# A change to a kernel

A Trainium2 kernel in raw Bass. Each change is traced through the code before it is run; then its result is given, and at the end why.

## The inputs

From the reference program:

~~~python
D_MODEL = 1024
BATCH = 1
SEQ = 1024
DEPTH = 1
DEC_BATCH = 8
DEC_SEQ = 8
PAST_LEN = 1024
PAGE_SIZE = 128
D_MIX = D_MODEL
HEAD_DIM = 64
H_GLA = (3 * D_MIX) // (8 * HEAD_DIM)
GLA_DK = HEAD_DIM // 2
GLA_DV = HEAD_DIM
GLA_LR = 16
GLA_GATE_NORM = 16.0
GLA_CHUNK = 64
GLA_W = H_GLA * GLA_DV
POOL_WIDTH = D_MIX // 4
POOL_WINDOWS = (2, 4, 8, 16)
POOL_GROUP = POOL_WIDTH // 4
POOL_HIST = 16 - 1
H_FOX = (3 * D_MIX) // (8 * HEAD_DIM)
FOX_W = H_FOX * HEAD_DIM
Q_BLOCK = 128
N_META = 16
EPS = 1e-6
SPLIT_SIZES = (H_GLA * GLA_DK, H_GLA * GLA_DK, GLA_W, GLA_LR, GLA_W,
               POOL_WIDTH, POOL_WIDTH,
               FOX_W, FOX_W, FOX_W, H_FOX, FOX_W)
D_IN = sum(SPLIT_SIZES)
SPLIT_IDX = tuple(sum(SPLIT_SIZES[:i + 1]) for i in range(len(SPLIT_SIZES) - 1))
kernel_name = "hymba_gla_pool_fox_step"
_drawn_inputs = setup_inputs
def setup_inputs(seed: int = 0) -> dict:
    key = jax.random.key(seed)
    ks = jax.random.split(key, 24)
    n_pages = PAST_LEN // PAGE_SIZE
    n_used = DEC_BATCH * n_pages
    n_phys = (n_used * 5) // 4
    nrm = jax.random.normal
    page_table = jax.random.permutation(ks[0], n_phys)[:n_used].reshape(DEC_BATCH, n_pages).astype(jnp.int32)
    fox_bias_base = jnp.linspace(1.0, 4.0, H_FOX)[None, :]
    return {
        "x_prompt": nrm(ks[1], (BATCH, SEQ, D_MODEL), jnp.float32),
        "x_sample": nrm(ks[2], (DEC_BATCH, DEC_SEQ, D_MODEL), jnp.float32),
        "cache_fox_k": nrm(ks[3], (DEPTH, n_phys, PAGE_SIZE, H_FOX, HEAD_DIM), jnp.float32),
        "cache_fox_v": nrm(ks[4], (DEPTH, n_phys, PAGE_SIZE, H_FOX, HEAD_DIM), jnp.float32),
        "cache_fox_logf": jax.nn.log_sigmoid(2.0 + 0.5 * nrm(ks[5], (DEPTH, n_phys, PAGE_SIZE, H_FOX), jnp.float32)),
        "state_gla": 0.5 * nrm(ks[6], (DEPTH, DEC_BATCH, H_GLA, GLA_DK, GLA_DV), jnp.float32),
        "state_pool": nrm(ks[7], (DEPTH, DEC_BATCH, POOL_HIST, POOL_WIDTH), jnp.float32),
        "page_table": page_table,
        "meta_tokens": nrm(ks[8], (N_META, D_MODEL), jnp.float32),
        "norm_pre": 1.0 + 0.05 * nrm(ks[9], (DEPTH, D_MODEL), jnp.float32),
        "norm_post": 1.0 + 0.05 * nrm(ks[10], (DEPTH, D_MODEL), jnp.float32),
        "w_in": nrm(ks[11], (DEPTH, D_MODEL, D_IN), jnp.float32) * D_MODEL ** -0.5,
        "gla_w_up": nrm(ks[12], (DEPTH, GLA_LR, H_GLA * GLA_DK), jnp.float32) * GLA_LR ** -0.5,
        "gla_b_gate": 0.1 * nrm(ks[13], (DEPTH, H_GLA * GLA_DK), jnp.float32),
        "gla_norm": 1.0 + 0.05 * nrm(ks[14], (DEPTH, GLA_DV), jnp.float32),
        "pool_w": nrm(ks[15], (DEPTH, 4, POOL_GROUP, POOL_GROUP), jnp.float32) * POOL_GROUP ** -0.5,
        "pool_scale": 1.0 + 0.1 * nrm(ks[16], (DEPTH, POOL_WIDTH), jnp.float32),
        "fox_b_f": fox_bias_base + 0.3 * nrm(ks[17], (DEPTH, H_FOX), jnp.float32),
        "w_out": nrm(ks[18], (DEPTH, D_MIX, D_MODEL), jnp.float32) * D_MIX ** -0.5,
    }
def setup_inputs(seed=0):
    import zlib
    import numpy as np
    out = dict(_drawn_inputs(seed))
    spreads = {}
    factors = {'cache_fox_logf': 3.956}
    for name, (base, spread) in spreads.items():
        noise = np.random.default_rng([zlib.crc32(name.encode()), seed]).standard_normal(out[name].shape)
        drawn = base * np.exp(spread * noise) if base else spread * noise
        out[name] = __import__('jax').numpy.asarray(drawn.astype(out[name].dtype))
    for name, factor in factors.items():
        out[name] = (out[name] * factor).astype(out[name].dtype)
    return out
~~~

## The kernel

This version passes the check below. Parts that the changes do not touch are left out, as marked.

~~~python
from contextlib import ExitStack
import concourse.bass as bass
from concourse import mybir
F32 = mybir.dt.float32
F32R = mybir.dt.float32r
BF16 = mybir.dt.bfloat16
I32 = mybir.dt.int32
ALU = mybir.AluOpType
ACT = mybir.ActivationFunctionType
AX = mybir.AxisListType
P = 128
D = 1024
KT = D // P
SEQ, NMETA = 1024, 16
NB, TS = 8, 8
LP = NMETA + SEQ
NS = NB * TS
NT = LP + NS
TH = NT // 3
NTILE = SEQ // P
H, HD = 6, 64
DK, DV = 32, 64
LR = 16
PAGE, NPAGE = 128, 8
PAST = PAGE * NPAGE
HIST = 15
CH = 64
# ... lines 28 to 50 left out
GBLOCKS = [(NMETA + P * j, P) for j in range(NTILE)] + [(LP, NS), (0, NMETA)]
PIECES = [(NMETA, SLOT), (NMETA + SLOT, SLOT), (NMETA + 2 * SLOT, NT - NMETA - 2 * SLOT)]
def side_jobs():
    s = {c: [] for c in range(NCHUNK)}
    s[0] = [("gate", g, t) for g in range(2) for t in range(3)]
    s[3] = [("logf_rows",), ("page_prefix",)]
    s[6] = [("nf_cols",)]
    s[4] = [("v_rows", b) for b in range(10)] + [("hist",), ("pool_last", 0)]
# ... lines 59 to 71 stand in the diff
    s[14] = [("k_rows", t) for t in range(9)]
    s[16] = [("fv_rows", t) for t in range(9)]
    return s
# ... lines 75 to 84 left out
SAMPLE_THIRDS = [(0, 344), (344, 688), (688, 1024)]
# ... lines 86 to 95 left out
        before = [(("s_probsT", b - 1, 0), 0.5), (("s_probsT", b - 1, 1), 0.6), (("s_attend", b - 1), 2.0),
                  (("s_outT", b - 1), 0.2)] if b else []
# ... lines 98 to 101 left out
def plan():
    steps = []
    def p1_cost(j, c):
        c0, c1 = p1_chunks(j)[c]
# ... lines 106 to 169 left out
RING = [k for c in range(NCHUNK) for k in SIDE[c]] + [k for t, k in PLAN if t == "R"]
RI = {k: i for i, k in enumerate(RING)}
# ... lines 172 to 183 left out
def build(nc, a, o):
    with ExitStack() as ctx:
        def sb(name, shape, dt=F32):
            return ctx.enter_context(nc.sbuf_tensor(name, shape, dt))
        def sem(name):
            return ctx.enter_context(nc.semaphore(name))
        YF = sb("YF", [P, 14 * NT])
        Y = YF[:, 0:8 * NT].rearrange("p (s t) -> p s t", t=NT)
        QK = YF[:, 8 * NT:14 * NT].rearrange("p (s t) -> p s t", t=NT)
        xrows = YF[:, 0:9 * D].rearrange("p (t n) -> p t n", n=D)
        VR = sb("VR", [P, 10, 384])
        ident = sb("ident", [P, P])
# ... lines 196 to 198 left out
        same_seq = sb("same_seq", [NS, NB])
# ... lines 200 to 225 left out
        head_of = small[:, 40:44]
        bfox = sb("bfox", [H, 1])
        w_up = sb("w_up", [LR, H * DK])
        ebend = sb("ebend", [P, 2, 25])
        gstate = sb("gstate", [P, 3, 2, DV])
# ... lines 231 to 244 left out
        _, kpage, pagesB, kT, sprob, q_diag, sprobT0, junk, n3, PT, acc, m3, rec = stage(
# ... lines 246 to 250 left out
        wol_a, _, yh0, yl0, yh1, yl1, xres, zout, woh, wol_b, gpost = stage(
# ... lines 252 to 255 left out
        wo_raw_a, _, wo_raw_b = stage(("wo_raw_a", [P, 6, D], F32), ("pad_b", [P, 6 * NT + 8 * D], F32),
# ... lines 257 to 260 left out
        E = RA[:, :].rearrange("p (s t) -> p s t", t=NT)
# ... lines 262 to 264 left out
        reset = Y[:, 7, :]
        ones_row = QK[0:NS, 5, 0:LP]
        logf, ftmp, fcum = QK[0:H, 0, :], QK[0:H, 1, :], QK[0:H, 2, :]
        page_lf = QK[0:NS, 3, 0:PAGE * H].rearrange("p (k h) -> p k h", h=H)
        page_F = QK[0:NS, 4, 0:PAGE * H].rearrange("p (h k) -> p h k", h=H)
        pv, psA, psB = Y[:, 5, :], Y[:, 6, :], Y[:, 7, :]
        hist_rows = Y[0:NB * HIST, 4, 0:256]
        HX = HIST + TS
        hx = [Y[:, 0, 192 * i:192 * i + NB * HX].rearrange("p (b t) -> p b t", b=NB) for i in range(2)]
        hA, hB = (Y[:, 0, 384 + 192 * i:384 + 192 * i + NB * HX].rearrange("p (b t) -> p b t", b=NB) for i in range(2))
# ... lines 275 to 284 stand in the diff
        xg = RA[:, 0:3 * D].rearrange("p (a k t) -> p a k t", a=3, k=KT)
        squares = RA[:, 3 * D:4 * D]
        rstd, refine = RA[:, 4 * D:4 * D + 9], RA[:, 4 * D + 9:4 * D + 18]
        sprobT = [sprobT0[:, :, :], RA[:, 5 * NT:5 * NT + 9 * 96].rearrange("p (g q) -> p g q", q=96)]
        v_new = q_odd[0:TS, :].rearrange("p (a n) -> p a n", a=2)
        s_rows = VR[0:96, 9, 0:P]
        nf_d = nc.dram_tensor("minus_F", [NB, H, PAST + TS], F32, kind="Internal").ap()
        nfp_d = nc.dram_tensor("minus_Fp", [H, LP], F32, kind="Internal").ap()
# ... lines 293 to 296 left out
        d_nf, d_fl, d_s0 = sem("d_nf"), sem("d_fl"), sem("d_s0")
        d_out = sem("d_out")
        d_pool_out, d_state_out, d_k_out = sem("d_pool_out"), sem("d_state_out"), sem("d_k_out")
# ... lines 300 to 312 left out
        ring_full = sem("ring_full")
# ... lines 314 to 323 left out
        acc_odd, acc_odd_dve = sem("acc_odd"), sem("acc_odd_dve")
        o_free, rec_done, y_fin = sem("o_free"), sem("rec_done"), sem("y_fin")
        page_scanned, fnew_done = sem("page_scanned"), sem("fnew_done")
# ... lines 327 to 332 stand in the diff
        qdiag_zero, qdiag_done = sem("qdiag_zero"), sem("qdiag_done")
        smax_done, sexp_done = sem("smax_done"), sem("sexp_done")
# ... lines 335 to 337 left out
        def place(key):
            i = RI[key]
# ... lines 340 to 352 left out
        def ring_ready(eng, key):
            eng.wait_ge(ring_full, RI[key] + 1)
            return bank(key)
        def freed(key):
            return place(key)[1]
        def drained(eng, key):
            _, free, before = place(key)
            eng.wait_ge(free, before + 1)
# ... lines 361 to 387 left out
        def head_rows(h):
            return slice(DK * (h % 4), DK * (h % 4) + DK)
        def group_rows(h):
            return slice(0, P) if h < 4 else slice(0, 64)
# ... lines 392 to 438 left out
        def _(sp):
# ... lines 440 to 460 left out
            for dst, src in ((bgate[:, 0:1], a["gla_b_gate"][0, 0:P].rearrange("(p a) -> p a", a=1)),
# ... lines 462 to 467 left out
                with nc.allow_non_contiguous_dma(reason="small vectors, one value per partition"):
                    sp.dma_start(dst, src).then_inc(d_const, 16)
            load_w(1)
            def outputs(c):
# ... lines 472 to 475 left out
                if c == 3:
# ... lines 477 to 479 left out
                    sp.dma_start(o["logf_p"][0, 0, P * NTILE:LP, :], logf_t[0:NMETA, NTILE, :]).then_inc(d_out, 16)
# ... lines 481 to 489 left out
                if c == 6:
                    sp.wait_ge(negF_done, 1)
                    sp.dma_start(nfp_d[:, :], ftmp[:, 0:LP]).then_inc(d_nfs, 16)
# ... lines 493 to 499 left out
                        sp.dma_start(o["pool_s"][0, b, HIST - TS:HIST, :],
                                     last_s[TS * b:TS * b + TS]).then_inc(d_pool_out, 16)
# ... lines 502 to 522 stand in the diff
                        store_rows("k", k_out, t, d_k_out)
                if c == 24:
                    sp.wait_ge(d_nfs, 16)
# ... lines 526 to 528 left out
                    for i in range(2):
                        sp.dma_start(nf_row[i], nfp_d[i:i + 1, :].to_broadcast([P, LP])).then_inc(d_nfp, 16)
# ... lines 531 to 534 left out
            def store_rows(which, src, t, done):
# ... lines 536 to 538 left out
                else:
                    sp.dma_start(dp[P * t:LP], src[0:NMETA, t, :]).then_inc(done, 16)
# ... lines 541 to 555 left out
            for b in range(NB):
                u = b % 2
                for g in range(NPAGE):
                    if b:
                        sp.wait_ge(ring_full, RI[("page_kT", b - 1, g // 4, 2)] + 1)
# ... lines 561 to 565 left out
                if b >= 2:
                    sp.wait_ge(ring_full, RI[("s_probsT", b - 2, 1)] + 1)
                for h in range(H):
                    r = 32 * (h // 2) + TS * (h % 2)
                    sp.dma_start(sprob[r:r + TS, u, :],
                                 nf_d[b, h:h + 1, :].to_broadcast([TS, PAST + TS])).then_inc(d_bias[u], 16)
# ... lines 572 to 575 left out
                sp.dma_start(v_new[:, u, :], VR[NMETA + TS * b:NMETA + TS * b + TS, NTILE, :]).then_inc(d_v[u], 16)
# ... lines 577 to 581 left out
            drained(sp, ("rows", 2))
            sp.dma_start(gpost[:, :], a["norm_post"][0:1, :].to_broadcast([P, D])).then_inc(d_post, 16)
            for n, t in enumerate(PROJ):
                m = P if t < NTILE else NS
                rows = slice(P * t, P * t + P)
                x, y = ((a["x_prompt"][0, rows], o["y_p"][0, rows]) if t < NTILE else
# ... lines 588 to 591 left out
                for half in range(2):
                    cols = slice(D // 2 * half, D // 2 * half + D // 2)
                    sp.wait_ge(y_done, 2 * n + half + 1)
# ... lines 595 to 601 stand in the diff
        def _(pool):
            g = pool
            n = [0]
            def link(ins):
                n[0] += 1
                ins.then_inc(pool_step, 1)
                g.wait_ge(pool_step, n[0])
            link(g.memset(wr[:, 0, :, LR:32], 0.0))
            g.memset(eps[:, :], EPS).then_inc(wz, 1)
            def keep(ap, pattern, base, mult, fill=0.0, op=ALU.is_ge, last=False):
# ... lines 612 to 712 left out
        def _(act):
            n = [0]
            def link(ins):
                n[0] += 1
                ins.then_inc(act_step, 1)
                act.wait_ge(act_step, n[0])
# ... lines 719 to 751 left out
            def drain(key):
                kind = key[0]
                if kind == "gate":
                    _, g, t = key
# ... lines 756 to 759 left out
                    act.activation(E[0:r, g, TH * t:TH * t + TH], src[0:r, 0:TH], ACT.Identity,
                                   bias=bgate[0:r, g:g + 1]).then_inc(freed(key), 1)
                elif kind == "logf_rows":
                    src = ring_ready(act, key)
                    act.activation(logf_t[:, 0:NTILE, :], src[:, 0:NTILE * H].rearrange("p (t h) -> p t h", h=H), ACT.Copy)
                    act.activation(logf_t[0:NMETA + NS, NTILE, :], src[0:NMETA + NS, NTILE * H:9 * H],
                                   ACT.Copy).then_inc(freed(key), 1)
                elif kind == "nf_cols":
                    src = ring_ready(act, key)
                    act.activation(nf_col[:, 0:NTILE, :], src[:, 0:NTILE * H].rearrange("p (t h) -> p t h", h=H), ACT.Copy)
                    act.activation(nf_col[0:NMETA, NTILE, :], src[0:NMETA, NTILE * H:9 * H],
                                   ACT.Copy).then_inc(freed(key), 1)
                elif kind == "v_rows":
# ... lines 773 to 775 left out
                    act.activation(VR[0:m, b, :], src[0:m, 0:384], ACT.Copy).then_inc(freed(key), 1)
                elif kind == "pool_last":
# ... lines 778 to 780 left out
                    act.activation(last_s[:, P * i:P * i + P], src[0:NS, P:2 * P], ACT.Copy).then_inc(freed(key), 1)
                elif kind == "pool":
                    _, i, q = key
# ... lines 784 to 787 left out
                    act.activation(Y[:, 3 + i, col:col + m], src[:, 0:m], ACT.Copy,
                                   scale=pscale[:, i:i + 1]).then_inc(freed(key), 1)
                elif kind == "kd_rows":
                    i = key[1]
                    src = ring_ready(act, key)
                    if i < 4:
                        act.activation(kd_rows[:, 2 * i:2 * i + 2, :],
                                       src[:, 0:384].rearrange("p (b n) -> p b n", b=2), ACT.Copy
                                       ).then_inc(freed(key), 1)
                    else:
                        act.activation(kd_rows[0:NS, 8, :], src[0:NS, 0:192], ACT.Copy)
                        act.activation(kd_meta, src[0:NMETA, 192:384], ACT.Copy).then_inc(freed(key), 1)
                elif kind == "out":
                    j = key[1]
                    src = ring_ready(act, key)
                    if j == 0:
                        act.wait_ge(d_pool_out, 16 * (NB + 1))
                    act.activation(Y[:, 0:3, NMETA + P * j:NMETA + P * j + P],
# ... lines 806 to 812 stand in the diff
                    src = ring_ready(act, key)
                    act.activation(E[:, 3 + i, col:col + m], src[:, 0:m], ACT.Ln, bias=eps[:, :]).then_inc(freed(key), 1)
                elif kind == "k_rows" or (kind == "fv_rows" and key[1] % 2 == 0):
                    t = key[1]
                    dst = k_out if kind == "k_rows" else VR
                    m = P if t < NTILE else NMETA + NS
                    src = ring_ready(act, key)
                    if key == ("k_rows", 0):
                        act.wait_ge(o_normed, 3)
                    act.activation(dst[0:m, t, :], src[0:m, 0:384], ACT.Copy).then_inc(freed(key), 1)
            def store(c):
                src = chunk_psum(c)
                done = in_free[c % 2]
                if c == C_LF:
                    act.wait_ge(in_full, c + 1)
                    act.activation(thirds(glr), src[0:LR], ACT.Copy)
                    act.activation(thirds(logf), src[32:32 + H], ACT.Copy).then_inc(done, 1)
                elif C_PV <= c < C_PV + 2:
# ... lines 831 to 835 left out
                    act.activation(thirds(pv), src, ACT.Copy).then_inc(done, 1)
                elif c == C_QKB:
                    act.wait_ge(in_full, c + 1)
                    act.activation(thirds(QK[0:64, 4, :]), src[64:P], ACT.Copy).then_inc(kb_moved, 1)
                elif C_FK <= c < C_FK + 3:
                    act.wait_ge(in_full, c + 1)
                    act.activation(thirds(QK[:, c - C_FK, :]), src, ACT.Copy).then_inc(done, 1)
# ... lines 843 to 849 stand in the diff
                    act.wait_ge(o_normed, 3)
                    if GATES.index(c) >= 2:
                        act.wait_ge(gated, GATES.index(c) - 1)
                    act.activation(thirds(gtmp[GATES.index(c) % 2]), src, ACT.Exp, scale=-1.0).then_inc(gexp_done, 1)
# ... lines 854 to 861 stand in the diff
                    act.wait_ge(zf_done, 1)
                    for t in range(3):
# ... lines 864 to 873 left out
                if c == 2:
                    act.wait_ge(b_done, 1)
                    for g, r in ((0, P), (1, 64)):
                        act.activation(E[0:r, g, :], E[0:r, 4 + g, :], ACT.Exp, scale=GATE)
                        act.activation(E[0:r, 2 + g, :], E[0:r, 4 + g, :], ACT.Exp, scale=-GATE).then_inc(e_done, 1)
                if c == 3:
                    act.wait_ge(kd_sub, 1)
                    for g, r in ((0, P), (1, 64)):
# ... lines 882 to 889 stand in the diff
                if c == 13:
                    for q in range(3):
                        drained(act, ("meansq", 2, q))
                    for i in range(3):
                        act.activation(E[:, 3 + i, NMETA:NT], E[:, 3 + i, NMETA:NT], ACT.Exp,
# ... lines 895 to 901 left out
            def softmax_exp(user):
                if user[0] == "P2":
                    unit = user[1:]
                    p, half, b = unit
                    _, n_, w = p2_shape(half, b)
                    s_ready(act, user)
                    if b == 0:
                        if p:
                            act.wait_ge(ring_full, RI[("sum", p - 1, half)] + 1)
# ... lines 911 to 928 left out
            def wo_high(k):
# ... lines 930 to 932 left out
                act.activation(woh[:, k, :], wo_raw[k], ACT.Copy).then_inc(wohi_done, 1)
# ... lines 934 to 943 left out
            for kind, key in PLAN:
# ... lines 945 to 954 left out
                elif key[0] == "page_kT":
                    _, b, i, p = key
# ... lines 957 to 968 left out
        def _(dve):
            n = [0]
            def link(ins):
                n[0] += 1
                ins.then_inc(dve_step, 1)
                dve.wait_ge(dve_step, n[0])
# ... lines 975 to 1003 left out
            def split_heads(j):
                c0, m = GBLOCKS[j]
                if j >= 2:
                    dve.wait_ge(ring_full, RI[("out", j - 2)] + 1)
# ... lines 1008 to 1012 left out
            def drain(key):
                kind = key[0]
                if kind == "page_prefix":
                    src = ring_ready(dve, key)
                    dve.wait_ge(page_scanned, H)
                    dve.scalar_tensor_tensor(out=page_F, in0=page_F, scalar=-1.0,
                                             in1=src[0:NS, 0:H, None].to_broadcast([NS, H, PAGE]),
                                             op0=ALU.mult, op1=ALU.subtract).then_inc(freed(key), 1)
                elif kind == "hist":
# ... lines 1022 to 1025 left out
                    ins.then_inc(freed(key), 1)
                elif kind == "state":
# ... lines 1028 to 1031 left out
                    if c == 0:
                        dve.tensor_copy(gstate[:, 0, 0, :], src[:, 0:DV])
                        dve.tensor_copy(gstate[0:64, 0, 1, :], src[0:64, DV:2 * DV]).then_inc(freed(key), 1)
                        return
                    drained(dve, ("state", c - 1))
# ... lines 1037 to 1040 left out
                    ins.then_inc(freed(key), 1)
                elif kind == "scores":
                    j = key[1]
                    src = ring_ready(dve, key)
                    for i in range(2):
                        r = slice(CH * i, CH * i + CH)
                        ins = dve.tensor_tensor(aT[r, j % 2, :, r], src[r, 0:384].rearrange("p (h t) -> p h t", h=H),
                                                causal[r, None, :].to_broadcast([CH, H, CH]), ALU.mult)
                    ins.then_inc(freed(key), 1)
                elif kind == "sample_scores":
# ... lines 1051 to 1073 stand in the diff
                done = in_free[c % 2]
                if C_GV <= c < C_GV + 3:
                    dve.wait_ge(in_full, c + 1)
                    dve.tensor_copy(thirds(Y[:, c - C_GV, :]), src).then_inc(done, 1)
                elif c == C_GKA:
                    dve.wait_ge(in_full, c + 1)
                    dve.wait_ge(kd_exp, 2)
                    dve.tensor_tensor(thirds(E[:, 2, :]), thirds(E[:, 2, :]), src, ALU.mult)
                    dve.tensor_tensor(thirds(E[:, 4, :]), thirds(E[:, 4, :]), src, ALU.mult).then_inc(done, 1)
                elif c == C_GQA:
                    dve.wait_ge(in_full, c + 1)
                    dve.scalar_tensor_tensor(out=thirds(E[:, 0, :]), in0=src, scalar=DK ** -0.5,
                                             in1=thirds(E[:, 0, :]), op0=ALU.mult, op1=ALU.mult).then_inc(done, 1)
                elif c == C_QKB:
# ... lines 1088 to 1092 left out
                    dve.scalar_tensor_tensor(out=thirds(E[0:64, 1, :]), in0=src[0:64], scalar=DK ** -0.5,
                                             in1=thirds(E[0:64, 1, :]), op0=ALU.mult, op1=ALU.mult).then_inc(done, 1)
                elif c in GATES:
                    g = gtmp[GATES.index(c) % 2]
                    dve.wait_ge(gexp_done, GATES.index(c) + 1)
                    if c < C_FG:
# ... lines 1099 to 1102 left out
                        for t in range(3):
                            c0, c1 = max(TH * t, NMETA), TH * t + TH
                            yt = Y[:, c - C_GG, c0:c1]
                            ins = dve.tensor_tensor(yt, yt, src[:, t, c0 - TH * t:], ALU.mult)
                    else:
                        y = Y[:, 5 + c - C_FG, :]
                        if c == C_FG:
                            dve.wait_ge(ring_full, RI[("fv_rows", 8)] + 1)
# ... lines 1111 to 1115 left out
                    dve.tensor_tensor(y, y, g if c >= C_FG else g[:, NMETA:NT], ALU.mult).then_inc(gated, 1)
            def pool_windows(i):
# ... lines 1118 to 1127 left out
                def add(dst, src, r, w):
# ... lines 1129 to 1152 left out
            def extra(c):
                if c == 0:
                    chunk_stored(dve, C_LF)
                    dve.wait_ge(d_const, 16 * 7)
                    dve.tensor_scalar(logf, logf, bfox[:, 0:1], None, ALU.add).then_inc(zf_done, 1)
# ... lines 1158 to 1177 left out
                if c == 2:
                    dve.wait_ge(e_done, 2)
                    for g, r in ((0, P), (1, 64)):
                        for s, e_, c0, c1, w in ((0, NMETA, 0, 1, NMETA), (NMETA, LP, 1, 17, CH), (LP, NT, 17, 25, TS)):
                            b = E[0:r, 4 + g, s:e_].rearrange("p (c t) -> p c t", t=w)
                            ins = dve.tensor_tensor(b, ebend[0:r, g, c0:c1, None].to_broadcast([r, c1 - c0, w]), b,
# ... lines 1184 to 1186 left out
                    for h in range(H):
                        dve.tensor_tensor_scan(page_F[:, h, :], ones_row[:, 0:PAGE], page_lf[:, :, h], 0.0,
                                               ALU.mult, ALU.add).then_inc(page_scanned, 1)
                if c == 3:
                    dve.wait_ge(consts_set, 3)
# ... lines 1192 to 1203 stand in the diff
                    pool_windows(c - C_PV)
                if c == C_PV + 1:
                    dve.wait_ge(d_fl, 16)
                    fs = f_sum[:, :].rearrange("h (b t) -> h b t", t=TS)
                    dve.tensor_tensor(fs, f_last[:, :, None].to_broadcast([H, NB, TS]), fs, ALU.subtract
                                      ).then_inc(fnew_done, 1)
                if c == 13:
                    dve.wait_ge(orstd_done, 3)
                    for i in range(3):
                        y = Y[:, i, NMETA:NT]
                        dve.scalar_tensor_tensor(out=y, in0=y, scalar=gnorm[:, 0:1], in1=E[:, 3 + i, NMETA:NT],
                                                 op0=ALU.mult, op1=ALU.mult).then_inc(o_normed, 1)
# ... lines 1216 to 1231 left out
            def row_max(user):
                _, p, j, c = user
                c0, c1 = p1_chunks(j)[c]
# ... lines 1235 to 1245 left out
            def split_max(p):
# ... lines 1247 to 1250 left out
                cols = n3[:, :, :].rearrange("p j (i c) -> p j i c", i=2)
# ... lines 1252 to 1278 left out
            for kind, key in PLAN:
# ... lines 1280 to 1297 left out
                if key[0] == "sum":
                    _, p, half = key
# ... lines 1300 to 1307 left out
                elif key[0] == "s_scores":
                    _, b, i = key
                    u = b % 2
                    c0, c1 = SAMPLE_THIRDS[i]
# ... lines 1312 to 1323 left out
                elif key[0] == "s_probsT":
                    _, b, part = key
# ... lines 1326 to 1340 left out
                elif key[0] == "s_outT":
                    src = ring_ready(dve, key)
                    c0 = LP + TS * key[1]
# ... lines 1344 to 1350 left out
        def _(pe):
# ... lines 1352 to 1371 left out
            def project_in(c):
# ... lines 1373 to 1381 left out
                for t in range(3):
                    if c == 0:
                        x_low_done(pe, (3, 6, 8)[t])
                    cols = slice(TH * t, TH * t + TH)
# ... lines 1386 to 1401 left out
            def side(key):
                kind = key[0]
                out = ring_take(pe, key)
                if kind == "gate":
                    _, g, t = key
# ... lines 1407 to 1445 left out
                elif kind == "pool":
                    _, i, q = key
# ... lines 1448 to 1462 left out
                elif kind == "state":
                    c = key[1]
                    b, r0, m = (9, 0, NMETA) if c == 0 else ((c - 1) // 2, CH * ((c - 1) % 2), CH)
                    if c == 0:
                        drained(pe, ("kd_rows", 4))
                        drained(pe, ("kd_rows", 3))
                        drained(pe, ("v_rows", 9))
                        drained(pe, ("v_rows", 8))
                    rows = slice(r0, r0 + m)
                    kd = kd_meta if c == 0 else kd_rows[rows, b, :]
                    for h in range(H):
                        ins = pe.matmul(out[head_rows(h), DV * (h // 4):DV * (h // 4) + DV],
                                        kd[:, DK * h:DK * h + DK], VR[rows, b, DV * h:DV * h + DV],
                                        start=True, stop=True)
# ... lines 1477 to 1486 stand in the diff
                    j = key[1]
# ... lines 1488 to 1527 stand in the diff
                    pe.wait_ge(osq_done, i + 1)
                    ins = pe.matmul(out[:, 0:m], block_mean[:, :], E[:, i, col:col + m], start=True, stop=True)
                elif kind in ("k_rows", "fv_rows"):
                    t = key[1]
                    src = QK if kind == "k_rows" else Y[:, 5:8, :]
# ... lines 1533 to 1539 left out
                ins.then_inc(ring_full, 1)
# ... lines 1541 to 1544 left out
            def page_kT(key):
                _, b, i, p = key
# ... lines 1547 to 1551 left out
                ins.then_inc(ring_full, 1)
            def sample_scores(key):
                _, b, i = key
                c0, c1 = SAMPLE_THIRDS[i]
# ... lines 1556 to 1569 left out
                ins.then_inc(ring_full, 1)
            def sample_probsT(key):
                _, b, part = key
# ... lines 1573 to 1575 left out
                for g in range(4):
                    c0 = PAGE * (4 * part + g)
# ... lines 1578 to 1581 left out
            def sample_attend(key):
# ... lines 1583 to 1588 left out
                for g in range(NPAGE + 1):
                    for p_ in range(3):
                        cols, qs = slice(P * p_, P * p_ + P), slice(32 * p_, 32 * p_ + 32)
# ... lines 1592 to 1600 left out
            def top_scores(user):
                _, p, j, c = user
                c0, c1 = p1_chunks(j)[c]
# ... lines 1604 to 1608 left out
                for i in range(2):
                    rows = slice(64 * i, 64 * i + 64)
# ... lines 1611 to 1617 left out
            def key_scores(user):
                _, p, half, b = user
# ... lines 1620 to 1623 left out
                for i in range(2):
                    rows = slice(64 * i, 64 * i + 64)
                    pe.matmul(s_head(user, i)[0:w, 0:n_], QK[rows, p, P * b:P * b + w], QK[rows, 3 + p, q0:q0 + n_],
                              start=True, stop=False)
                for i in range(2):
                    rows = slice(64 * i, 64 * i + 64)
# ... lines 1630 to 1649 left out
            def prob_sums(key):
                _, p, half = key
# ... lines 1652 to 1664 left out
            def project_out(user):
# ... lines 1666 to 1673 left out
                for half in range(2):
                    cols = slice(512 * half, 512 * half + 512)
# ... lines 1676 to 1727 left out
~~~

## The check

Each version is built for the chip and then run in the instruction-level simulator with its race detector on. The run must end, and the outputs must be finite and agree with the reference within bounds. A version can fail by a data race, a semaphore race, a deadlock, NaN or inf, wrong values, a read of memory that it has not written, or a refusal by the build. The simulator fills memory that was never written with NaN and refuses most reads of bytes that still belong to an earlier tile.

## Change 1, to the kernel above

~~~diff
--- before.py
+++ after.py
@@ -59,13 +59,12 @@
     s[5] = [("pool_last", 1)] + [("pool", 0, i) for i in range(3)]
     s[6] += [("pool", 1, i) for i in range(3)]
     s[8] = [("kd_rows", i) for i in range(5)] + [("state", 0)]
-    gla = []
+    gla = [("sample_q",)]
     for j in range(NTILE):
         if j:
             gla += [("out", j - 1)]
         gla += [("scores", j), ("state", 2 * j + 1), ("state", 2 * j + 2)]
-    gla += [("sample_scores",), ("out", 7), ("sample_out", 0), ("sample_out", 1), ("sample_out", 2)]
-    gla += [("sample_state", g, i) for g in range(2) for i in range(2)]
+    gla += [("sample_scores",), ("out", 7), ("sample_out",), ("sample_state", 0), ("sample_state", 1)]
     for c in range(4):
         s[9 + c] = gla[len(gla) * c // 4:len(gla) * (c + 1) // 4]
     s[13] = [("meansq", i, q) for i in range(3) for q in range(3)]
@@ -275,10 +274,14 @@
         last_p, last_s = Y[0:HIST, 1, 0:256], Y[0:NS, 1, 256:512]
         kd_rows = Y[:, 5:7, :].rearrange("p s t -> p (s t)")[:, 0:9 * 192].rearrange("p (b n) -> p b n", n=192)
         kd_meta = QK[0:NMETA, 4, H * P:H * P + 192]
-        kd_seq = Y[:, 5:7, :].rearrange("p s t -> p (s t)")[0:NS, 0:NB * 192].rearrange("p (b n) -> p b n", n=192)
+        kd_seq = Y[:, 5:7, :].rearrange("p s t -> p (s t)")[0:NS, 0:NB * 192].rearrange("p (h n) -> p h n", h=H)
+        repeat = QK[:, 3, 0:4 * P].rearrange("p (h n) -> p h n", h=4)
         aT = YF[:, 5 * NT + 9 * 192:5 * NT + 9 * 192 + 2 * H * P].rearrange("p (a h t) -> p a h t", a=2, h=H)
         q_heads = [x.rearrange("p (h t) -> p h t", h=H) for x in (QK[:, 4, 0:H * P], q_odd[:, :])]
-        gstate_s = QK[:, 5, 0:2 * NB * DV].rearrange("p (g b v) -> p g b v", g=2, b=NB)
+        gstate_s = QK[:, 5, 0:2 * H * DV].rearrange("p (j h v) -> p j h v", j=2, h=H)
+        es = QK[:, 5, 2 * H * DV:2 * H * DV + 2 * H]
+        es_all = QK[:, 5, 2 * H * DV + 2 * H:2 * H * DV + 2 * H + NB * H].rearrange("p (a i) -> p a i", i=4)
+        q_seq = VR[:, 9, :].rearrange("p (h t) -> p h t", h=H)
         k_out = RA[:, 0:9 * 384].rearrange("p (t n) -> p t n", n=384)
         gtmp = [E[:, 4, :], E[:, 5, :]]
         gate_parts = [(E[:, 0, :], E[:, 2, :]), (E[0:64, 1, :], E[0:64, 3, :]), (logf, ftmp)]
@@ -327,6 +330,7 @@
         kb_moved = sem("kb_moved")
         qheads_done = sem("qheads_done")
         pool_done, kdseq_done, s0_scaled = sem("pool_done"), sem("kdseq_done"), sem("s0_scaled")
+        repeat_done = sem("repeat_done")
         osq_done, orstd_done, o_normed = sem("osq_done"), sem("orstd_done"), sem("o_normed")
         gexp_done, gated = sem("gexp_done"), sem("gated")
         sprob_zero = sem("sprob_zero")
@@ -502,21 +506,20 @@
                     sp.dma_start(o["pool_s"][0, :, 0:HIST - TS, :],
                                  a["state_pool"][0, :, TS:HIST, :]).then_inc(d_out, 16)
                     sp.wait_ge(fnew_done, 1)
-                    for g, n in ((0, 4), (1, 2)):
-                        sp.dma_start(gstate_s[0:DK * n, g],
-                                     a["state_gla"][0, :, 4 * g:4 * g + n].rearrange("b h k v -> (h k) b v")
-                                     ).then_inc(d_s0, 16)
+                    for b in range(NB):
+                        sp.dma_start(gstate_s[DK * (b % 4):DK * (b % 4) + DK, b // 4],
+                                     a["state_gla"][0, b].rearrange("h k v -> k h v")).then_inc(d_s0, 16)
                 if c == 12:
                     drained(sp, ("state", NCH))
                     for g, n in ((0, 4), (1, 2)):
                         sp.dma_start(o["gla_p"][0, 0, 4 * g:4 * g + n].rearrange("h k v -> (h k) v"),
                                      gstate[0:DK * n, NCH % 3, g, :]).then_inc(d_out, 16)
                 if c == 12:
-                    drained(sp, ("sample_state", 1, 1))
-                    drained(sp, ("sample_state", 1, 0))
-                    for g, n in ((0, 4), (1, 2)):
-                        sp.dma_start(o["gla_s"][0, :, 4 * g:4 * g + n].rearrange("b h k v -> (h k) b v"),
-                                     gstate_s[0:DK * n, g]).then_inc(d_state_out, 16)
+                    drained(sp, ("sample_state", 0))
+                    drained(sp, ("sample_state", 1))
+                    for b in range(NB):
+                        sp.dma_start(o["gla_s"][0, b].rearrange("h k v -> k h v"),
+                                     gstate_s[DK * (b % 4):DK * (b % 4) + DK, b // 4]).then_inc(d_state_out, 16)
                 if c == 14:
                     for t in range(9):
                         drained(sp, ("k_rows", t))
@@ -595,7 +598,7 @@
                     sp.dma_start(y[:, cols], zout[0:m, cols]).then_inc(d_y, 16)
             sp.wait_ge(d_y, 32 * len(PROJ))
             sp.wait_ge(d_k_out, 16 * 10)
-            sp.wait_ge(d_state_out, 32)
+            sp.wait_ge(d_state_out, 16 * NB)
             sp.wait_ge(d_pool_out, 16 * (NB + 1))
             sp.wait_ge(d_out, 16 * (3 + 1 + 2 + 10))
         @block.gpsimd
@@ -806,7 +809,8 @@
                                    src[:, 0:384].rearrange("p (g t) -> p g t", g=3), ACT.Copy).then_inc(freed(key), 1)
                 elif kind == "sample_out":
                     src = ring_ready(act, key)
-                    act.activation(Y[:, key[1], LP:NT], src[:, 0:NS], ACT.Copy).then_inc(freed(key), 1)
+                    act.activation(Y[:, 0:3, LP:NT], src[:, 0:3 * NS].rearrange("p (c t) -> p c t", c=3), ACT.Copy
+                                   ).then_inc(freed(key), 1)
                 elif kind == "meansq":
                     _, i, q = key
                     col, m = PIECES[q]
@@ -843,7 +847,7 @@
                 elif c in C_FQ:
                     act.wait_ge(in_full, c + 1)
                     if c == C_FQ[2]:
-                        act.wait_ge(d_state_out, 32)
+                        act.wait_ge(d_state_out, 16 * NB)
                     act.activation(thirds(QK[:, 3 + C_FQ.index(c), :]), src, ACT.Copy, scale=HD ** -0.5).then_inc(done, 1)
                 elif c in GATES:
                     act.wait_ge(in_full, c + 1)
@@ -854,8 +858,8 @@
                 elif C_FV <= c < C_FV + 3:
                     act.wait_ge(in_full, c + 1)
                     if c == C_FV:
-                        for key in [("sample_state", 1, 0), ("sample_state", 1, 1)]:
-                            drained(act, key)
+                        drained(act, ("sample_state", 0))
+                        drained(act, ("sample_state", 1))
                     act.activation(thirds(Y[:, 5 + c - C_FV, :]), src, ACT.Copy).then_inc(done, 1)
             def extra(c):
                 if c == 0:
@@ -882,8 +886,7 @@
                         act.activation(E[0:r, 4 + g, :], E[0:r, 4 + g, :], ACT.Exp, scale=GATE)
                         act.activation(ebend[0:r, g, :], ebend[0:r, g, :], ACT.Exp, scale=GATE).then_inc(kd_exp, 1)
                 if c == 12:
-                    for i in range(3):
-                        drained(act, ("sample_out", i))
+                    drained(act, ("sample_out",))
                     drained(act, ("out", 7))
                     for i in range(3):
                         act.activation(E[:, i, NMETA:NT], Y[:, i, NMETA:NT], ACT.Square).then_inc(osq_done, 1)
@@ -1051,23 +1054,37 @@
                     src = ring_ready(dve, key)
                     dve.tensor_tensor(aT[0:NS, 0, :, 0:NS], src[0:NS, 0:384].rearrange("p (h t) -> p h t", h=H),
                                       causal_s[:, None, :].to_broadcast([NS, H, NS]), ALU.mult).then_inc(freed(key), 1)
-                    dve.tensor_tensor(kd_seq, kd_rows[0:NS, 8:9, :].to_broadcast([NS, NB, 192]),
-                                      same_seq[:, :, None].to_broadcast([NS, NB, 192]), ALU.mult).then_inc(kdseq_done, 1)
+                    dve.tensor_tensor(kd_seq.rearrange("p h (b k) -> p h b k", b=NB),
+                                      kd_rows[0:NS, 8, :].rearrange("p (h k) -> p h k", h=H)[:, :, None, :].to_broadcast(
+                                          [NS, H, NB, DK]),
+                                      same_seq[:, None, :, None].to_broadcast([NS, H, NB, DK]), ALU.mult
+                                      ).then_inc(kdseq_done, 1)
                 elif kind == "fv_rows" and key[1] % 2:
                     src = ring_ready(dve, key)
                     dve.tensor_copy(VR[:, key[1], :], src[:, 0:384]).then_inc(freed(key), 1)
+                elif kind == "sample_q":
+                    src = ring_ready(dve, key)
+                    dve.wait_ge(ring_full, RI[("state", 0)] + 1)
+                    link(dve.tensor_tensor(es_all, src[:, H * NS:H * NS + H * NB].rearrange("p (a i) -> p a i", i=4),
+                                           head_of[:, None, :].to_broadcast([P, 2 * H, 4]), ALU.mult))
+                    for j in range(2):
+                        cols = slice(32 * j, 32 * j + 32)
+                        ins = dve.tensor_tensor(
+                            q_seq[:, :, cols].rearrange("p h (i t) -> p h i t", t=TS),
+                            src[:, 0:H * NS].rearrange("p (h t) -> p h t", h=H)[:, :, cols].rearrange(
+                                "p h (i t) -> p h i t", t=TS),
+                            head_of[:, None, :, None].to_broadcast([P, H, 4, TS]), ALU.mult)
+                    ins.then_inc(freed(key), 1)
+                    link(dve.tensor_reduce(es[:, :, None], es_all, AX.X, ALU.add))
                 elif kind == "sample_state":
-                    _, g, i = key
-                    r = P if g == 0 else 64
+                    j = key[1]
                     src = ring_ready(dve, key)
-                    if (g, i) == (0, 0):
-                        for gg, rr in ((0, P), (1, 64)):
-                            dve.tensor_tensor(gstate_s[0:rr, gg], gstate_s[0:rr, gg],
-                                              ebend[0:rr, gg, 17:25, None].to_broadcast([rr, NB, DV]),
-                                              ALU.mult).then_inc(s0_scaled, 1)
-                        dve.wait_ge(s0_scaled, 2)
-                    part = gstate_s[0:r, g, 4 * i:4 * i + 4, :]
-                    dve.tensor_tensor(part, part, src[0:r, 0:4 * DV].rearrange("p (b v) -> p b v", v=DV),
+                    if j == 0:
+                        dve.tensor_tensor(gstate_s, gstate_s, es.rearrange("p (h j) -> p j h", j=2)[
+                            :, :, :, None].to_broadcast([P, 2, H, DV]), ALU.mult).then_inc(s0_scaled, 1)
+                        dve.wait_ge(s0_scaled, 1)
+                    part = gstate_s[:, j]
+                    dve.tensor_tensor(part, part, src[:, 0:H * DV].rearrange("p (h v) -> p h v", h=H),
                                       ALU.add).then_inc(freed(key), 1)
             def store(c):
                 src = chunk_psum(c)
@@ -1192,12 +1209,15 @@
                     dve.tensor_scalar(ftmp[:, 0:LP], fcum[:, 0:LP], -1.0, None, ALU.mult).then_inc(negF_done, 1)
                 if c == C_QKB:
                     dve.wait_ge(in_free[0], C_QKB // 2 + 1)
-                    for x in (gstate[64:P, :, 1, :], gstate_s[64:P, 1], q_heads[0][64:P, 4:H, :], q_heads[1][64:P, 4:H, :]):
+                    for x in (gstate[64:P, :, 1, :], q_heads[0][64:P, 4:H, :], q_heads[1][64:P, 4:H, :]):
                         dve.memset(x, 0.0)
                     dve.wait_ge(ring_full, RI[("pool", 1, 2)] + 1)
                     dve.memset(aT[:, :, :, :], 0.0)
                     split_heads(0)
                     split_heads(1)
+                    dve.tensor_copy(repeat.rearrange("p h (i k) -> p h i k", i=4),
+                                    ident[:, :].rearrange("p (h k) -> p h k", h=4)[:, :, None, :].to_broadcast([P, 4, 4, DK])
+                                    ).then_inc(repeat_done, 1)
                 if c == C_PV:
                     dve.wait_ge(consts_set, 4)
                 if c in (C_PV, C_PV + 1):
@@ -1477,10 +1497,10 @@
                 elif kind == "scores":
                     j = key[1]
                     pe.wait_ge(qheads_done, j + 1)
-                    for i in range(2):
-                        c0 = NMETA + P * j + CH * i
-                        for h in range(H):
-                            r = group_rows(h)
+                    for h in range(H):
+                        r = group_rows(h)
+                        for i in range(2):
+                            c0 = NMETA + P * j + CH * i
                             ins = pe.matmul(out[CH * i:CH * i + CH, CH * h:CH * h + CH], E[r, 2 + h // 4, c0:c0 + CH],
                                             q_heads[j % 2][r, h, CH * i:CH * i + CH], start=True, stop=True)
                 elif kind == "out":
@@ -1488,40 +1508,50 @@
                     drained(pe, ("scores", j))
                     drained(pe, ("state", 2 * j + 1))
                     drained(pe, ("state", 2 * j))
-                    for h in range(H):
-                        rows = slice(64 * (h % 2), 64 * (h % 2) + 64)
-                        dst = out[rows, P * (h // 2):P * (h // 2) + P]
-                        pe.matmul(dst, VR[:, j, DV * h:DV * h + DV], aT[:, j % 2, h, :], start=True, stop=False,
-                                  skip_group_check=True)
+                    for c in range(3):
+                        pair = [(h, out[64 * (h % 2):64 * (h % 2) + 64, P * c:P * c + P]) for h in (2 * c, 2 * c + 1)]
+                        for h, dst in pair:
+                            pe.matmul(dst, VR[:, j, DV * h:DV * h + DV], aT[:, j % 2, h, :], start=True, stop=False,
+                                      skip_group_check=True)
                         for i in range(2):
-                            ins = pe.matmul(dst[:, CH * i:CH * i + CH], gstate[:, (2 * j + i) % 3, h // 4, :],
-                                            q_heads[j % 2][:, h, CH * i:CH * i + CH], start=False, stop=(i == 1),
-                                            skip_group_check=True)
+                            for h, dst in pair:
+                                ins = pe.matmul(dst[:, CH * i:CH * i + CH], gstate[:, (2 * j + i) % 3, h // 4, :],
+                                                q_heads[j % 2][:, h, CH * i:CH * i + CH], start=False, stop=(i == 1),
+                                                skip_group_check=True)
                 elif kind == "sample_scores":
                     pe.wait_ge(qheads_done, NTILE + 1)
                     for h in range(H):
                         r = group_rows(h)
                         ins = pe.matmul(out[0:NS, CH * h:CH * h + CH], E[r, 2 + h // 4, LP:NT],
                                         q_heads[0][r, h, 0:NS], start=True, stop=True)
+                elif kind == "sample_q":
+                    pe.wait_ge(repeat_done, 1)
+                    for h in range(H):
+                        r, g = group_rows(h), h // 4
+                        rep = repeat[r, h % 4, :]
+                        pe.matmul(out[:, NS * h:NS * h + NS], rep, E[r, g, LP:NT], start=True, stop=True)
+                        ins = pe.matmul(out[:, H * NS + NB * h:H * NS + NB * h + NB], rep, ebend[r, g, 17:25],
+                                        start=True, stop=True)
                 elif kind == "sample_out":
                     drained(pe, ("sample_scores",))
-                    pe.wait_ge(d_s0, 32)
-                    for h in (2 * key[1], 2 * key[1] + 1):
-                        rows = slice(64 * (h % 2), 64 * (h % 2) + 64)
-                        pe.matmul(out[rows, 0:NS], VR[0:NS, 8, DV * h:DV * h + DV], aT[0:NS, 0, h, 0:NS],
-                                  start=True, stop=False, skip_group_check=True)
-                        for b in range(NB):
-                            ins = pe.matmul(out[rows, TS * b:TS * b + TS], gstate_s[:, h // 4, b, :],
-                                            q_heads[0][:, h, TS * b:TS * b + TS],
-                                            start=False, stop=(b == NB - 1), skip_group_check=True)
+                    drained(pe, ("sample_q",))
+                    pe.wait_ge(d_s0, 16 * NB)
+                    for c in range(3):
+                        pair = [(h, out[64 * (h % 2):64 * (h % 2) + 64, NS * c:NS * c + NS]) for h in (2 * c, 2 * c + 1)]
+                        for h, dst in pair:
+                            pe.matmul(dst, VR[0:NS, 8, DV * h:DV * h + DV], aT[0:NS, 0, h, 0:NS],
+                                      start=True, stop=False, skip_group_check=True)
+                        for j in range(2):
+                            for h, dst in pair:
+                                ins = pe.matmul(dst[:, 32 * j:32 * j + 32], gstate_s[:, j, h, :],
+                                                q_seq[:, h, 32 * j:32 * j + 32], start=False, stop=(j == 1),
+                                                skip_group_check=True)
                 elif kind == "sample_state":
-                    _, g, i = key
+                    j = key[1]
                     pe.wait_ge(kdseq_done, 1)
-                    for h in range(4 * g, min(4 * g + 4, H)):
-                        for b in range(4):
-                            ins = pe.matmul(out[head_rows(h), DV * b:DV * b + DV],
-                                            kd_seq[:, 4 * i + b, DK * h:DK * h + DK], VR[0:NS, 8, DV * h:DV * h + DV],
-                                            start=True, stop=True)
+                    for h in range(H):
+                        ins = pe.matmul(out[:, DV * h:DV * h + DV], kd_seq[:, h, P * j:P * j + P],
+                                        VR[0:NS, 8, DV * h:DV * h + DV], start=True, stop=True)
                 elif kind == "meansq":
                     _, i, q = key
                     col, m = PIECES[q]
~~~

### Trace

1. Hunks in order.
- `side_jobs`: `gla` gains `("sample_q",)` at its head; three `sample_out` keys become one and four `sample_state` keys become two.
- Views: `kd_seq` becomes (h, 256) in Y 5..6; `repeat` is in QK slot 3, columns 0:512; `gstate_s` in QK 5, 0:768; `es` 768:780; `es_all` 780:828; `q_seq` is VR slot 9.
- Semaphore `repeat_done` is added.
- SP: eight state loads on `d_s0`, eight stores on `d_state_out`, and a new tail wait.
- ACT: one `sample_out` drain; waits on `d_state_out` and on the new keys.
- DVE: new `kd_seq` product, `sample_q` drain, `sample_state` drain; one memset dropped; `repeat` written.
- PE: `scores` and `out` reordered; new `sample_q`, `sample_out`, `sample_state`.

2. Job list. 1 + 31 (eight pairs of three plus seven `out`) + 5 = 37 keys. The cuts `37*c//4` are 0, 9, 18, 27, 37. Chunk 9 gets `sample_q, scores 0, state 1, state 2, out 0, scores 1, state 3, state 4, out 1`; chunk 12 gets the last ten, all sample jobs among them. `RI` is derived from the list, so `ring_full` targets and places shift together. The body of `place` is left out; the visible `freed` and `drained` both take the semaphore from it, and `drained` the count too. Whether it names kinds cannot be seen.

3. Views by size. `gstate_s` is 2·6·64 = 768 columns; `es` 12; `es_all` 8·6 = 48, ending at 828 < 1104. `q_seq` is 6·64 = 384, exactly one VR slot. `kd_seq` is 6·256 = 1536 columns, while its source `kd_rows[0:NS, 8, :]` sits at 1536:1728, so source and destination are disjoint.

4. `repeat`. Is anything live in QK 3? `page_lf` uses rows 0:64, columns 0:768. Its visible readers are the DVE scans at chunk 2, and DVE waits `page_scanned` at `H` in its `page_prefix` drain, before the copy at `C_QKB`. The copy gives `repeat[p, h, 32i+k] = ident[p, 32h+k]`, with `ident` the identity. The next writer is ACT's `QK[:, 3 + C_FQ.index(c), :]` after `in_full`. If `C_FQ[0]` comes after chunk 9, `project_in` follows the `sample_q` matmuls on PE, and the Trainium skill (TensorE) states that matmuls start and complete in program order. The chunk constants are left out; `C_FQ[1]` must already lie after the `q_heads[0]` reads of chunk 12, which suggests a late `C_FQ[0]` without proving it.

5. `sample_q` matmuls. For h=0, rows 0:128 and `repeat[.., 0, :]` give out[(i,k), n] = E[k, 0, LP+n]. For h=5, rows 0:64 and `h % 4` = 1 select row 32+k of group 1; ident columns 32:64 have their ones in rows 32:64, inside the slice. Outputs fill 384 + 48 = 432 fp32 columns, within one bank. Every matmul is its own start and stop, so the cleared bits hurt nothing. E's query slots are final: DVE wrote them in its `C_GQA` and `C_QKB` stores, the same values `split_heads` serves, and `repeat_done` comes later on that queue. `ebend` is exponentiated by ACT with `kd_exp`, and DVE waits `kd_exp` 2 at `C_GKA`. Could PE wait for ever? `scores 0` in the same chunk already needed `qheads_done` from the same DVE block, so no new cycle arises.

6. `sample_q` drain. `es_all[a, i]` is PSUM column 384 + 8h + 4j + i, so a = 2h + j, masked by `head_of`. Summing over i leaves the decay of sequence 4j + p//32. The writer of `head_of` is left out; its name and four columns fit a 32-row block mask. `link` waits between the product and the reduction, and after the reduction, so both same-engine read-after-writes are covered. `q_seq` j=0 covers columns 0:32, j=1 covers 32:64: all 384 bytes-columns on all 128 partitions are written. VR slot 9 still holds meta values for `state 0`; DVE waits `RI[("state", 0)] + 1` first. PE then waits `drained(pe, ("sample_q",))`, whose increment is on the last `q_seq` write.

7. Correction to step 6: "bytes-columns" should read fp32 columns; coverage is unchanged.

8. Operand ranks. The deepest patterns are [P,6,4,8], [NS,6,8,32], [P,2,6,64] and [P,4,4,32]: partition plus three free dims. The Trainium skill's vector state page describes `s3s3d3_tt` as three 3-D patterns, and SBUF's page takes partitions apart from the later dims, so three free dims fit. Each tensor instruction has at most one PSUM input and its SBUF operands start at partition 0.

9. State loads. b=0 goes to partitions 0:32, j=0; b=3 to 96:128, j=0; b=7 to 96:128, j=1. Eight 32-row pieces cover 128 × 2 × 6 × 64 completely, so dropping the memset of `gstate_s[64:P, 1]` leaves no hole. `fnew_done` still orders them behind the DVE scans that read `ones_row`. PE waits 16·8 = 128, the full total, so no partial count is used.

10. `sample_out`. K=128 contraction over (i,k): `q_seq` is nonzero only where p//32 = i, so columns 32j+8i+t receive state b = 4j+i. Two groups are open together in one bank: does the second start erase the first? They write partitions 0:64 and 64:128. The Trainium skill's PSUM page gives the cleared region as bank × written quadrants, so quadrants 2 and 3 are cleared without touching 0 and 1. The next c clears bits only after the previous pair is complete, and data stays. The same answer covers `out`, whose i=0 and i=1 halves add on columns the first matmul wrote. `scores` only permutes independent outputs.

11. ACT drain copies [128, 3, 64] from columns 0:192 into `Y[:, 0:3, LP:NT]`, matching head pairs c. The later squares wait `drained(act, ("sample_out",))`, which follows every E read of `sample_q` on PE.

12. `sample_state`. `kd_seq[:, h, 128j:128j+128]` gives rows (i,k) for b = 4j+i, output 6·64 = 384 columns. DVE overwrites `kd_rows` 0..7 only after `sample_scores` is full, hence after all state matmuls. Scaling `gstate_s` waits for `sample_state 0`, behind `sample_out` on PE, so the old state was read first. `s0_scaled` is waited at 1, matching one increment, before the add. `j=1` adds into the other half, already scaled.

13. Stores. SP drains both keys and issues eight stores: 128. ACT at `C_FQ[2]` and the tail both wait `16 * NB`; that also protects `es`, read before the adds. `C_FV` waits for both drains, which cover `kd_seq` reads. `d_out` loses nothing, since `gla_s` used `d_state_out` before.

14. Weighing. No visible access is unordered or unwritten, and the algebra matches the old update. The riskiest new access is `q_seq` over VR slot 9, closed by `dve.wait_ge(ring_full, RI[("state", 0)] + 1)`. The residual doubt is the hidden position of `C_FQ[0]` against `repeat`, and hidden uses of key names. The forecast is that the check is met.

Verdict before the run: it passes the check (chance of passing: 82 in 100).

### Result

The version passed the check.

## Why change 1 passed

A near version deadlocked:

~~~text
DeadlockException: Deadlock detected!
simulate(): machine quiescent with 40 timeline(s) still parked — deadlock:
  Core 0: PE waits for DVE, DVE waits for PE.
  Core 0: PE is stuck at I-5661 (Matmult, kernel.py:1532): repeat_done (Sem205) is 0 and must be >= 1. DVE I-3662 (TensorCopy, kernel.py:1218) would add 1, but comes 14 instructions after I-3645, where DVE is stuck.
  Core 0: DVE is stuck at I-3645 (EventSemaphore, just
~~~

From that version to this one:

~~~diff
--- before.py
+++ after.py
@@ -59,6 +59,6 @@
     s[5] = [("pool_last", 1)] + [("pool", 0, i) for i in range(3)]
     s[6] += [("pool", 1, i) for i in range(3)]
-    s[8] = [("kd_rows", i) for i in range(5)] + [("state", 0), ("sample_q",)]
-    gla = []
+    s[8] = [("kd_rows", i) for i in range(5)] + [("state", 0)]
+    gla = [("sample_q",)]
     for j in range(NTILE):
         if j:
~~~

The change could most easily have broken at the new PE wait `pe.wait_ge(repeat_done, 1)`. Its only increment ends the DVE block `if c == C_QKB:`, behind `dve.wait_ge(in_free[0], C_QKB // 2 + 1)` and `dve.wait_ge(ring_full, RI[("pool", 1, 2)] + 1)`.

The line that keeps it right is `gla = [("sample_q",)]`, which makes the job the first of chunk 9. That chunk already held `scores` 0 and 1, whose `pe.wait_ge(qheads_done, j + 1)` appears to depend on `split_heads(0)` and `split_heads(1)` in the same DVE block, just before the `repeat` copy (the increment itself is left out). PE could already wait for that block there.

The near version put `("sample_q",)` at the end of `s[8]`. Its message shows PE stuck in a matmul with `repeat_done` at 0, and DVE stuck 14 instructions before the TensorCopy that would add 1, in a cycle with PE. DVE's wait is cut off in the message. It cannot be the `ring_full` wait, since `("pool", 1, 2)` stands in chunk 6, ahead of `sample_q` in `RING`. It is likely one shortly before the `C_QKB` block, DVE's own `ring_ready` wait for `sample_q`, which needs the very job that PE is stuck in.

The rule comes from code and message: PE runs its jobs in order, so a job must not wait for a DVE increment that itself needs this job or later PE work.

The trace in hindsight. The forecast was right. Step 5 decided it: "scores 0 in the same chunk already needed `qheads_done` from the same DVE block". It did not note that one chunk earlier the same wait closes a cycle.

Step 2 is false in "all sample jobs among them": chunk 12 holds four of the five, as `sample_q` is first in chunk 9, which the same step lists.

Steps 2, 4, 5 and 6 rested partly on left-out lines: `place`, the chunk constants, `split_heads` and the writer of `head_of`. The pass settles the doubts on `C_FQ[0]` against `repeat` and on hidden uses of key names for the simulator; a run on the chip is not run.

To carry over. When a new job on an in-order engine waits for a one-time setup on another engine, find what that setup, and the work ahead of it on its own queue, waits for, and place the job where none of those waits needs this job or later work on the job's engine.
